# A change to a kernel

A Trainium2 kernel in Tile for eight cores. Each change is traced through the code before it is run; then its result is given, and at the end why.

## The inputs

From the reference program:

~~~python
D_MODEL = 1024
BATCH = 1
SEQ = 512
DEPTH = 2
N_A_LAYERS = DEPTH // 2
N_B_LAYERS = DEPTH - N_A_LAYERS
GDN_HEADS = 8
GDN_DK = 128
GDN_DV = 128
GDN_QK_WIDTH = GDN_HEADS * GDN_DK
GDN_V_WIDTH = GDN_HEADS * GDN_DV
GDN_CONV = 4
GDN_CHUNK = 64
GDN_IN_WIDTH = 2 * GDN_QK_WIDTH + 2 * GDN_V_WIDTH + 2 * GDN_HEADS
FOX_HEADS = 16
FOX_HD = 64
FOX_WIDTH = FOX_HEADS * FOX_HD
FOX_QBLOCK = 128
KV_WIDTH = 2 * FOX_WIDTH + FOX_HEADS
D_FF = int(math.ceil(8 * D_MODEL / 3 / 256) * 256)
RMS_EPS = 1e-6
kernel_name = "yoco_gdn_fox_hybrid"
_drawn_inputs = setup_float32
def setup_float32(seed: int = 0) -> dict:
    key = jax.random.key(0)
    ks = jax.random.split(key, 20)
    f32 = jnp.float32
    def w(k, shape, fan_in):
        return jax.random.normal(k, shape, f32) * (fan_in ** -0.5)
    def gain(k, shape):
        return 1.0 + 0.1 * jax.random.normal(k, shape, f32)
    x = jax.random.normal(ks[0], (BATCH, SEQ, D_MODEL), f32)
    a_init = jax.random.uniform(ks[9], (N_A_LAYERS, GDN_HEADS), f32, 1.0, 16.0)
    dt = jnp.exp(jax.random.uniform(ks[10], (N_A_LAYERS, GDN_HEADS), f32, math.log(1e-3), math.log(0.1)))
    return {
        "x": x,
        "pre_mix_norm": gain(ks[1], (DEPTH, D_MODEL)),
        "post_mix_norm": gain(ks[2], (DEPTH, D_MODEL)),
        "pre_ffn_norm": gain(ks[3], (DEPTH, D_MODEL)),
        "post_ffn_norm": gain(ks[4], (DEPTH, D_MODEL)),
        "w_ffn_in": w(ks[5], (DEPTH, D_MODEL, 2 * D_FF), D_MODEL),
        "w_ffn_out": w(ks[6], (DEPTH, D_FF, D_MODEL), D_FF),
        "gdn_w_in": w(ks[7], (N_A_LAYERS, D_MODEL, GDN_IN_WIDTH), D_MODEL),
        "gdn_conv": w(ks[8], (N_A_LAYERS, GDN_CONV, 2 * GDN_QK_WIDTH + GDN_V_WIDTH), GDN_CONV),
        "gdn_a_log": jnp.log(a_init),
        "gdn_dt_bias": dt + jnp.log(-jnp.expm1(-dt)),
        "gdn_out_norm": gain(ks[11], (N_A_LAYERS, GDN_DV)),
        "gdn_w_out": w(ks[12], (N_A_LAYERS, GDN_V_WIDTH, D_MODEL), GDN_V_WIDTH),
        "kv_norm": gain(ks[13], (D_MODEL,)),
        "w_kv": w(ks[14], (D_MODEL, KV_WIDTH), D_MODEL),
        "b_forget": 2.0 + 0.5 * jax.random.normal(ks[15], (FOX_HEADS,), f32),
        "fox_w_q": w(ks[16], (N_B_LAYERS, D_MODEL, FOX_WIDTH), D_MODEL),
        "fox_w_o": w(ks[17], (N_B_LAYERS, FOX_WIDTH, D_MODEL), FOX_WIDTH),
    }
def setup_float32(seed=0):
    import zlib
    import numpy as np
    out = dict(_drawn_inputs(seed))
    spreads = {}
    factors = {}
    for name, (base, spread) in spreads.items():
        noise = np.random.default_rng([zlib.crc32(name.encode()), seed]).standard_normal(out[name].shape)
        drawn = base * np.exp(spread * noise) if base else spread * noise
        out[name] = __import__('jax').numpy.asarray(drawn.astype(out[name].dtype))
    for name, factor in factors.items():
        out[name] = (out[name] * factor).astype(out[name].dtype)
    return out
def setup_inputs():
    return {k: jnp.asarray(v).astype(jnp.bfloat16) for k, v in setup_float32(0).items()}
~~~

## The kernel

This version passes the check below. Parts that the changes do not touch are left out, as marked.

~~~python
import math
import ml_dtypes
import numpy as np
import concourse.bass as bass
from concourse import mybir
CORES = [list(range(8))]
ALU = mybir.AluOpType
DepClass = mybir.DependencyClass
ACTF = mybir.ActivationFunctionType
AX = mybir.AxisListType.X
BF = mybir.dt.bfloat16
F32 = mybir.dt.float32
EPS = 1e-6
NEG = -1e30
LEVELS = [1, 2, 4, 8, 16, 32, 64]
FT = [(0, 128), (128, 128), (256, 96)]
def input_shard_spec():
    eight = ("core_a", "core_b", "hbm")
    return {
        "w_ffn_out": (None, eight, None),
        "gdn_a_log": (None, eight),
        "gdn_dt_bias": (None, eight),
        "b_forget": (eight,),
    }
# ... lines 25 to 34 left out
def kernel(tc, ins, outs):
    nc = tc.nc
    out = outs[0]
    PE, V, S, G, Q = nc.tensor, nc.vector, nc.scalar, nc.gpsimd, nc.sync
# ... lines 39 to 41 left out
    NB = cb_np.shape[1]
    with tc.sbuf_pool(name="sb", bufs=1) as pool, tc.sbuf_pool(name="wk", bufs=2) as work, tc.sbuf_pool(name="one", bufs=1) as one, tc.psum_pool(name="pa", bufs=4) as pa, tc.psum_pool(name="pb", bufs=4) as pb:
        def sb(name, shape, dt=BF):
            return pool.tile(shape, dt, name=name)
        def wk(tag, shape, dt=BF):
            return work.tile(shape, dt, name=tag, tag=tag)
        turn = [0]
        def bank(which=None, bf=False):
            if which is None:
                which = turn[0]
                turn[0] ^= 1
            shape, dt = ([128, 1024], BF) if bf else ([128, 512], F32)
            return (pb.tile(shape, dt, name="psb", tag="psb") if which else pa.tile(shape, dt, name="psa", tag="psa"))
        def bankb(which=None):
            return bank(which, True)
        xs = wk("hg", [128, 4, 1024])
        for b in range(4):
            Q.dma_start(out=xs[:, b, :], in_=ins["x"][0][b * 128:(b + 1) * 128])
        identt = sb("identt", [128, 128])
        S.dma_start(out=identt[:], in_=id_d[:, :])
        ident = identt[:]
        rows = sb("rows", [128, 128])
        S.dma_start(out=rows[0:16], in_=ins["pre_mix_norm"][:, :].rearrange("l (k p) -> (l k) p", p=128))
        pid = Q.partition_id()
        win = ins["gdn_w_in"][0].rearrange("(k p) c -> p k c", p=128)
        wqkvz = sb("wqkvz", [128, 8, 512])
        def load_w(j):
            Q.dma_start(out=wqkvz[:, :, j * 128:(j + 1) * 128], in_=win[:, :, bass.ds(pid * 128 + j * 1024, 128)])
        wba = sb("wba", [128, 8, 2])
        load_w(1)
        for j in range(2):
            Q.dma_start(out=wba[:, :, j:j + 1], in_=win[:, :, bass.ds(pid + 4096 + 8 * j, 1)])
        gsc = sb("gsc", [128, 2])
        Q.dma_start(out=gsc[:, 0:1], in_=ins["gdn_a_log"][:, :].partition_broadcast(128).rearrange("q a b -> q (a b)"))
        Q.dma_start(out=gsc[:, 1:2], in_=ins["gdn_dt_bias"][:, :].partition_broadcast(128).rearrange("q a b -> q (a b)"))
        rowc = sb("rowc", [16, 128])
        for j in (1, 0, 2):
            Q.dma_start(out=rowc[4 * j:4 * j + 4, :], in_=ins["gdn_conv"][0][:, bass.ds(pid * 128 + j * 1024, 128)])
        Q.dma_start(out=rowc[12:13], in_=ins["gdn_out_norm"][:, :])
        cb = sb("cb", [128, NB])
        Q.dma_start(out=cb[:], in_=cb_d[:, :])
        maskA = cb[:, 0:128]
        maskB = cb[:, 128:256]
        lmask = [cb[:, 256 + 64 * i:320 + 64 * i] for i in range(7)]
        o1 = 256 + 64 * 7
        m1t = cb[:, o1:o1 + 64]
        trib = cb[:, o1 + 64:o1 + 192]
        for j in (0, 2, 3):
            load_w(j)
        for i, nm in enumerate(["post_mix_norm", "pre_ffn_norm", "post_ffn_norm"]):
            Q.dma_start(out=rows[16 * i + 16:16 * i + 32], in_=ins[nm][:, :].rearrange("l (k p) -> (l k) p", p=128))
        Q.dma_start(out=rows[64:72], in_=ins["kv_norm"][:].rearrange("(k p) -> k p", p=128))
        bfg = sb("bfg", [128, 2])
        Q.dma_start(out=bfg[:], in_=ins["b_forget"][:].partition_broadcast(128))
        xq = sb("xq", [64, 1024])
        Q.dma_start(out=xq[:], in_=ins["x"][0][bass.ds(pid * 64, 64)])
        wout = one.tile([128, 8, 1024], BF, name="wout", tag="wo")
        Q.dma_start(out=wout[:], in_=ins["gdn_w_out"][0].rearrange("(k p) c -> p k c", p=128))
# ... lines 100 to 120 left out
        def order(after, before, cls=DepClass.NoSync):
            tc.add_manual_dep(after.ins, before.ins.name, mybir.DependencyInfo(cls, mybir.DependencyReason.DATA), reason="order")
        acts, tables = [], []
        def act(*a, **kw):
            i = S.activation(*a, **kw)
            if tables:
                order(i, tables[-1])
            acts.append(i)
            return i
        def table(name):
            t = S.preload_act_table_set(name)
            for i in acts:
                order(t, i)
            if tables:
                order(t, tables[-1])
            acts.clear()
            tables.append(t)
        LNEXP, SILU = "natural_log_exp_and_others", "silu_and_others"
# ... lines 139 to 142 left out
        eps = epst[:, 0:1]
        onesb_t = sb("onesb", [128, 128])
        V.memset(onesb_t[:], 1.0)
        onesb = onesb_t[:]
# ... lines 147 to 149 left out
        cpad = sb("cpad", [128, 3, 515])
        V.memset(cpad[:, :, 0:3], 0.0)
        normf = sb("normf", [128, 72], F32)
        def nbc(i):
            return normf[:, i * 8:i * 8 + 8].unsqueeze(2).to_broadcast([128, 8, 64])
        PRE_MIX, POST_MIX, PRE_FFN, POST_FFN, KVN = 0, 2, 4, 6, 8
        def v3(t):
            return t[:].rearrange("p (k t) -> p k t", k=8)
        def ch(i):
            return slice(i * 128, (i + 1) * 128)
        def all_gather(dst, src, pattern="R p k t -> S p k (R t)"):
            with tc.collective(replica_groups=CORES, shared_outs=[dst], sems=1) as cc:
                (s,) = cc.sems
                inc = cc.remote_dma_broadcast_einops(dst, src, remote_sem=s, repeat=pattern)
                cc.wait_inc(s, inc, acquire=[dst])
        def all_to_all(dst, src):
            with tc.collective(replica_groups=CORES, shared_outs=[dst], sems=1) as cc:
                (s,) = cc.sems
                inc = cc.remote_dma_broadcast_einops(dst, src, remote_sem=s, rearrange="R p S f -> S p R f")
                cc.wait_inc(s, inc, acquire=[dst])
        def tok3(ap):
            return ap.rearrange("p (r t) -> p r t", r=8)
        def half(t, s, which):
            return t.rearrange("p (n two s) -> p n two s", two=2, s=s)[:, :, which, :]
        def ns(ap, s):
            return ap.rearrange("p (n s) -> p n s", s=s)
        def bc128(c):
            return c.to_broadcast([128, 128])
        def colb(c):
            return c.unsqueeze(2).to_broadcast([128, 4, 128])
        zz = sb("zz", [128, 512])
# ... lines 181 to 185 left out
        def warm(n):
            for _ in range(n):
                w_ = bank(1)
                PE.matmul(w_[:], zz[:, 0:128], zz[:], start=True, stop=True)
        manual = tc.manual_schedule(engines={mybir.EngineType.PE, mybir.EngineType.Activation, mybir.EngineType.DVE})
        manual.__enter__()
        junk = [one.tile([128, 512], BF, name="junk%d" % i, tag="fs%d" % (3 + i)) for i in range(2)]
        hA = wk("hg", [128, 8, 512])
        ssx = sb("ssx", [128, 4, 4], F32)
        identft = sb("identf", [128, 128], F32)
        identf = identft[:]
        V.tensor_copy(identf, ident)
        T = [sb("T%d" % i, [128, 256]) for i in range(2)]
        X = [sb("X%d" % i, [128, 256]) for i in range(2)]
        def stats(b):
            act(junk[0][:], xs[:, b, 0:512], ACTF.Square, accum_out=ssx[:, 0, b:b + 1])
            V.tensor_tensor_reduce(junk[1][:], xs[:, b, 512:1024], xs[:, b, 512:1024], 1.0, 0.0, ALU.mult, ALU.add, ssx[:, 1, b:b + 1])
        def xpose(hf, tps):
            for b in (2 * hf, 2 * hf + 1):
                for k in range(8):
                    c0 = (k % 4) * 256 + (b % 2) * 128
                    PE.transpose(tps[k // 4][:, c0:c0 + 128], xs[:, b, ch(k)], ident)
        def evac(hf, tps):
            for k in (0, 5, 1, 6, 2, 7, 3, 4):
                src = tps[k // 4][:, (k % 4) * 256:(k % 4) * 256 + 256]
                dst = hA[:, k, hf * 256:hf * 256 + 256]
                if k < 5:
                    V.tensor_scalar(dst, src, normf[:, k:k + 1], None, ALU.mult)
                else:
                    act(dst, src, ACTF.Copy, scale=normf[:, k:k + 1])
        warm(5)
        nps = bankb(1)
        PE.transpose(nps[:, 0:16], rows[0:16, :], ident[0:16, 0:16])
        stats(0)
        V.tensor_copy(normf[:, 0:16], nps[:, 0:16])
        tps0 = [bankb(0) for _ in range(2)]
        xpose(0, tps0)
        stats(1)
        evac(0, tps0)
        tps1 = [bankb(0) for _ in range(2)]
        xpose(1, tps1)
        evac(1, tps1)
        stats(2)
        stats(3)
        rr = ssx[:, 2, :]
        V.tensor_tensor(rr, ssx[:, 0, :], ssx[:, 1, :], ALU.add)
        act(rr, rr, ACTF.Ln, bias=eps, scale=1.0 / 1024)
        act(rr, rr, ACTF.Exp, scale=-0.5)
        def proj(j, which):
            p_ = bank(which)
            def mms(ks):
                for k in ks:
                    PE.matmul(p_[:], wqkvz[:, k, ch(j)], hA[:, k, :], start=(k == 0), stop=(k == 7))
            return p_, mms
        kproj, kmm = proj(1, 0)
        kmm(range(8))
        cps_ = bankb(1)
        PE.transpose(cps_[:, 0:13], rowc[0:13, :], ident[0:13, 0:13])
        ctf = sb("ctf", [128, 13], F32)
        V.tensor_copy(ctf[:], cps_[:, 0:13])
        onf = ctf[:, 12:13]
        cdiag = sb("cdiag", [128, 12, 128])
        for j in (4, 5, 6, 7):
            V.tensor_scalar(cdiag[:, j, :], ident, ctf[:, j:j + 1], None, ALU.mult)
        for j in (0, 1, 2, 3, 8, 9, 10, 11):
            G.tensor_scalar(cdiag[:, j, :], ident, ctf[:, j:j + 1], None, ALU.mult)
        ba = bank(1)
        for j in range(4):
            for k in range(8):
                PE.matmul(ba[:, 2 * j:2 * j + 2], hA[:, k, ch(j)], wba[:, k, :], start=(k == 0), stop=(k == 7))
        qproj, qmm = proj(0, 1)
        qmm(range(4))
        rsp = bank(0)
        for i in range(4):
            PE.matmul(rsp[:, ch(i)], bc128(rr[:, i:i + 1]), identf, start=True, stop=True)
        rsb = sb("rsb", [128, 512], F32)
        act(rsb[:], rsp[:], ACTF.Copy)
        qmm(range(4, 8))
        gsf = sb("gsf", [128, 4], F32)
        V.tensor_copy(gsf[:, 0:2], gsc[:])
        act(gsf[:, 2:3], gsf[:, 0:1], ACTF.Exp)
        nega, dtb = gsf[:, 2:3], gsf[:, 1:2]
        bav = ba[:, 0:8].rearrange("p (j c) -> p c j", c=2)
        sm = sb("sm", [128, 18, 4], F32)
        vv = sm[:, 0:2, :]
        sp2 = sm[:, 2:4, :]
        spb, spa = sm[:, 2, :], sm[:, 3, :]
        g, lnb, beta, nG, eG, ekd, egl, be, Gc, Gb = [sm[:, i, :] for i in range(6, 16)]
        V.tensor_tensor(vv, bav, rr.unsqueeze(1).to_broadcast([128, 2, 4]), ALU.mult)
        V.tensor_scalar(vv[:, 0, :], vv[:, 0, :], -1.0, None, ALU.mult)
        V.tensor_scalar(vv[:, 1, :], vv[:, 1, :], dtb, None, ALU.add)
        act(sp2, vv, ACTF.Abs)
        act(sp2, sp2, ACTF.Exp, scale=-1.0)
        act(sp2, sp2, ACTF.Ln, bias=1.0)
        V.tensor_tensor(cpad[:, 1, 3:515], kproj[:], rsb[:], ALU.mult)
        trif = sb("trif", [128, 128], F32)
        V.tensor_copy(trif[:], trib)
        tri = trif[:]
        V.scalar_tensor_tensor(sp2, vv, 0.0, sp2, ALU.max, ALU.add)
        V.tensor_scalar(g, spa, nega, -1.0, ALU.mult, ALU.mult)
        V.tensor_scalar(lnb, spb, -1.0, None, ALU.mult)
        def conv(j, which):
            p_ = bank(which)
            for i in range(4):
                PE.matmul(p_[:], cdiag[:, 4 * j + i, :], cpad[:, j, i:i + 512], start=(i == 0), stop=(i == 3))
            return p_
        sg_ = {}
        def sig1(src, n):
            sg_[n] = (wk("sg_e", [128, 512], F32), wk("sg_s", [128, 512]))
            act(sg_[n][0][:], src, ACTF.Exp, scale=-1.0)
        def sig2(n):
            act(sg_[n][0][:], sg_[n][0][:], ACTF.Ln, bias=1.0)
        def sig3(n):
            act(sg_[n][1][:], sg_[n][0][:], ACTF.Exp, scale=-1.0)
            return sg_[n][1]
        convk = conv(1, 0)
        gps = bank(1)
        PE.matmul(gps[:, 0:4], tri, g, start=True, stop=True)
        PE.matmul(gps[:, 4:8], onesf, g, start=True, stop=True)
        V.tensor_tensor(Gb, gps[:, 0:4], lnb, ALU.add)
        V.tensor_scalar(nG, gps[:, 0:4], -1.0, None, ALU.mult)
        V.tensor_copy(Gc, gps[:, 0:4])
        V.tensor_tensor(ekd, gps[:, 4:8], nG, ALU.add)
        sig1(convk[:], "k")
        sig2("k")
        growb = bank(0)
        for i in range(4):
            PE.matmul(growb[:, ch(i)], bc128(Gb[:, i:i + 1]), identf, start=True, stop=False)
            PE.matmul(growb[:, ch(i)], ident, maskB, start=False, stop=True)
        sgk = sig3("k")
        ck = sb("cv1", [128, 512])
        V.tensor_tensor(ck[:], convk[:], sgk[:], ALU.mult)
        sqk = wk("sq", [128, 512])
        V.tensor_tensor(sqk[:], ck[:], ck[:], ALU.mult)
        g3 = bank(1)
        for i in range(4):
            PE.matmul(g3[:, ch(i)], bc128(Gc[:, i:i + 1]), identf, start=True, stop=False)
            PE.matmul(g3[:, ch(i)], ident, maskB, start=False, stop=True)
        decTb = sb("decTb", [128, 512])
        for i in range(4):
            act(decTb[:, ch(i)], growb[:, ch(i)], ACTF.Exp, bias=nG[:, i:i + 1])
        vproj, vmm = proj(2, 1)
        vmm(range(0, 4))
        V.tensor_tensor(cpad[:, 0, 3:515], qproj[:], rsb[:], ALU.mult)
        for i in range(2):
            for t in (T, X):
                V.tensor_copy(t[i][:].rearrange("p (i c) -> p i c", i=2), ident.unsqueeze(1).to_broadcast([128, 2, 128]))
        kn = bank(0)
        PE.matmul(kn[:], onesb, sqk[:], start=True, stop=True)
        vmm(range(4, 8))
        lnr = wk("lnr", [128, 512], F32)
        act(lnr[:], kn[:], ACTF.Ln, bias=eps)
        rnk = wk("rn", [128, 512])
        act(rnk[:], lnr[:], ACTF.Exp, scale=-0.5)
        kT = sb("kT", [128, 512])
        V.tensor_tensor(kT[:], ck[:], rnk[:], ALU.mult)
        convq = conv(0, 1)
        kkp = bank(0)
        for i in range(4):
            PE.matmul(kkp[:, ch(i)], kT[:, ch(i)], kT[:, ch(i)], start=True, stop=True)
        U = sb("U", [128, 512])
        for g2 in range(2):
            gs = slice(256 * g2, 256 * g2 + 256)
            V.tensor_tensor(U[:, gs], kkp[:, gs], decTb[:, gs], ALU.mult)
        V.tensor_tensor(cpad[:, 2, 3:515], vproj[:], rsb[:], ALU.mult)
        wps = {}
        def stepA_pe(li, j):
            s = LEVELS[li]
            wp = wps[j] = bank(0)
            for i in range(2):
                r_ = half(ident if s == 1 else T[j][:, ch(i)], s, 0)
                PE.matmul(ns(wp[:, i * 64:(i + 1) * 64], s), U[:, ch(2 * j + i)], r_, start=True, stop=True)
        def stepA_dve(li, j):
            s = LEVELS[li]
            wp = wps[j]
            if s == 1:
                w1 = wk("w1", [128, 128])
                V.tensor_tensor(w1[:].rearrange("p (i c) -> p i c", i=2), wp[:, 0:128].rearrange("p (i c) -> p i c", i=2),
                                lmask[0].unsqueeze(1).to_broadcast([128, 2, 64]), ALU.mult)
                V.tensor_tensor(half(T[j][:], 1, 0), half(T[j][:], 1, 0), w1[:].unsqueeze(2), ALU.add)
                return
            V.tensor_tensor(half(Ws[j][li - 1][:], s, 0).rearrange("p (i n) s -> p i n s", i=2), wp[:, 0:128].rearrange("p (i n s) -> p i n s", i=2, s=s),
                            ns(lmask[li], s).unsqueeze(1).to_broadcast([128, 2, 64 // s, s]), ALU.mult)
        def stepX1(j):
            x1 = wk("x1", [128, 128])
            V.tensor_tensor(x1[:].rearrange("p (i c) -> p i c", i=2), half(U[:, 256 * j:256 * j + 256], 1, 1).rearrange("p (i n) o -> p i (n o)", i=2),
                            m1t.unsqueeze(1).to_broadcast([128, 2, 64]), ALU.mult)
            V.tensor_tensor(half(X[j][:], 1, 1), half(X[j][:], 1, 1), x1[:].unsqueeze(2), ALU.add)
# ... lines 374 to 387 left out
        kd = sb("kd", [128, 4, 128])
        decT = sb("decT", [128, 512])
        eGr = sb("eGr", [128, 512])
        zs = sb("zs", [128, 512])
        gz = sb("gz", [128, 512])
        cq = sb("cv0", [128, 512])
        vT = sb("cv2", [128, 512])
        qT = sb("qT", [128, 512])
        qd = sb("qd", [128, 512])
        aqk = sb("aqk", [128, 512])
        h = {}
        def f_smalls():
            act(eG, gps[:, 0:4], ACTF.Exp)
            act(egl, gps[:, 4:8], ACTF.Exp)
            act(beta, lnb, ACTF.Exp)
            act(ekd, ekd, ACTF.Exp)
            act(be, Gb, ACTF.Exp)
        def f_grow2():
            grow2 = bank(1)
            for i in range(4):
                PE.matmul(grow2[:, ch(i)], bc128(Gc[:, i:i + 1]), identf, start=True, stop=True)
            act(eGr[:], grow2[:], ACTF.Exp)
            G.tensor_tensor(qd[:], qT[:], eGr[:], ALU.mult)
        def f_dec():
            for i in range(4):
                act(decT[:, ch(i)], g3[:, ch(i)], ACTF.Exp, bias=nG[:, i:i + 1])
        def f_qmul():
            V.tensor_tensor(cq[:], convq[:], sg_["q"][1][:], ALU.mult)
            h["sqq"] = wk("sq", [128, 512])
            G.tensor_tensor(h["sqq"][:], cq[:], cq[:], ALU.mult)
        def f_qn():
            h["qn"] = bank(1)
            PE.matmul(h["qn"][:], onesb, h["sqq"][:], start=True, stop=True)
        def f_qln():
            h["lnq"] = wk("lnr", [128, 512], F32)
            act(h["lnq"][:], h["qn"][:], ACTF.Ln, bias=eps)
        def f_qex():
            h["rnq"] = wk("rn", [128, 512])
            act(h["rnq"][:], h["lnq"][:], ACTF.Exp, scale=-0.5, bias=epst[:, 1:2])
        def f_qT():
            V.tensor_tensor(qT[:], cq[:], h["rnq"][:], ALU.mult)
        def f_qk():
            h["qk"] = bank(1)
            for i in range(4):
                PE.matmul(h["qk"][:, ch(i)], kT[:, ch(i)], qT[:, ch(i)], start=True, stop=True)
        def f_aqk():
            V.tensor_tensor(aqk[:], h["qk"][:], decT[:], ALU.mult)
        def f_ktp():
            h["ktp"] = bankb(1)
            for i in range(4):
                PE.transpose(h["ktp"][:, ch(i)], kT[:, ch(i)], ident)
        def k3():
            return h["ktp"][:, 0:512].rearrange("p (i d) -> p i d", i=4)
        def f_rhsk():
            for i in range(4):
                act(rhs[:, i, 0:128], h["ktp"][:, ch(i)], ACTF.Copy, scale=be[:, i:i + 1])
        def f_kd():
            for i in range(4):
                act(kd[:, i, :], h["ktp"][:, ch(i)], ACTF.Copy, scale=ekd[:, i:i + 1])
        def f_cv(a, b):
            def f():
                if a == 0:
                    h["cv"] = bank(1)
                for i in range(a, b):
                    PE.matmul(h["cv"][:], cdiag[:, 8 + i, :], cpad[:, 2, i:i + 512], start=(i == 0), stop=(i == 3))
            return f
        def f_vmul():
            V.tensor_tensor(vT[:], h["cv"][:], sg_["v"][1][:], ALU.mult)
        def f_vtp():
            h["vtp"] = bankb(1)
            for i in range(4):
                PE.transpose(h["vtp"][:, ch(i)], vT[:, ch(i)], ident)
        def f_rhsv():
            V.tensor_tensor(rhs[:, :, 128:256], h["vtp"][:, 0:512].rearrange("p (i d) -> p i d", i=4), colb(beta), ALU.mult)
        def f_z(a, b):
            def f():
                if a == 0:
                    h["z"] = proj(3, 1)
                h["z"][1](range(a, b))
            return f
        def f_zs():
            V.tensor_tensor(zs[:], h["z"][0][:], rsb[:], ALU.mult)
        def f_gz():
            G.tensor_tensor(gz[:], zs[:], sg_["z"][1][:], ALU.mult)
        mid = {
            (0, 0): [lambda: sig1(convq[:], "q"), lambda: sig2("q")],
            (0, 1): [lambda: sig3("q"), f_qmul],
            (1, 0): [f_smalls],
            (1, 1): [lambda: sig1(h["cv"][:], "v")],
            (2, 0): [lambda: sig2("v")],
            (2, 1): [f_qln],
            (3, 0): [f_qex],
            (3, 1): [f_qT],
            (4, 0): [lambda: sig3("v"), f_vmul],
            (4, 1): [f_zs],
            (5, 0): [f_aqk],
            (5, 1): [f_rhsv],
        }
        pe_at = {
            (0, 1): [f_cv(0, 2)],
            (1, 0): [f_cv(2, 4)],
            (1, 1): [f_ktp],
            (2, 0): [f_qn, f_z(0, 1)],
            (2, 1): [f_z(1, 3)],
            (3, 0): [f_z(3, 5)],
            (3, 1): [f_z(5, 6)],
            (4, 0): [f_qk, f_z(6, 7)],
            (4, 1): [f_z(7, 8), f_vtp],
            (5, 0): [f_grow2],
        }
        late = {
            (1, 1): [f_dec],
            (2, 1): [f_rhsk],
            (3, 1): [f_kd],
            (5, 0): [lambda: sig1(zs[:], "z")],
            (5, 1): [lambda: sig2("z")],
            (6, 0): [lambda: sig3("z"), f_gz],
        }
        mid[(4, 1)] = []
        mid[(5, 0)] = [f_zs, f_aqk]
        def run(tab, key):
            for f in tab.get(key, []):
                f()
        stepA_pe(0, 0)
        stepA_pe(0, 1)
        stepA_dve(0, 0)
        run(mid, (0, 0))
        stepX1(0)
        run(pe_at, (0, 0))
        stepA_pe(1, 0)
        stepA_dve(0, 1)
        run(mid, (0, 1))
        stepX1(1)
        run(pe_at, (0, 1))
        for li in range(1, 7):
            for j in range(2):
                stepA_dve(li, j)
                if j == 0:
                    stepA_pe(li, 1)
                elif li < 6:
                    stepA_pe(li + 1, 0)
                run(mid, (li, j))
                stepB(li, j)
                run(pe_at, (li, j))
                run(late, (li, j))
        wu = sb("wu", [128, 4, 256])
        MT = sb("MT", [128, 2, 128])
# ... lines 535 to 553 left out
        def mt(j):
            c = 1 + j
            mp = bank(0)
            PE.matmul(mp[:, 0:128], wu[:, c, 0:128], kd[:, c, :], start=True, stop=True)
            V.scalar_tensor_tensor(MT[:, j, :], ident, egl[:, c:c + 1], mp[:, 0:128], ALU.mult, ALU.subtract)
        def qeff(lo, hi):
            qp = bank(0)
            for i in range(lo, hi):
                PE.matmul(qp[:, ch(i)], wu[:, i, 0:128], aqk[:, ch(i)], start=True, stop=True)
            V.tensor_tensor(qe[:, 128 * lo:128 * hi], qd[:, 128 * lo:128 * hi], qp[:, 128 * lo:128 * hi], ALU.subtract)
# ... lines 564 to 607 left out
        manual.__exit__(None, None, None)
        def warm_on(src, n):
            for _ in range(n):
                w_ = bank()
                PE.matmul(w_[:], zz[:, 0:128], src, start=True, stop=True)
        SEGS = [(0, 6), (6, 2)]
        def out_proj(o_, w_, name):
# ... lines 615 to 624 left out
            return segs
        def sumsq(segs, extra=None):
            ss = bank()
            for t, c0, n in segs:
# ... lines 629 to 634 left out
            return ss
        def scaled(dst, segs, w):
            for t, c0, n in segs:
                V.tensor_tensor(dst[:, c0 * 64:(c0 + n) * 64].rearrange("p (k t) -> p k t", k=n), t[:, 0:n * 64].rearrange("p (k t) -> p k t", k=n),
                                w[:, c0:c0 + n].unsqueeze(2).to_broadcast([128, n, 64]), ALU.mult)
        def rs_of(ss, out_, dt):
            ln = wk("ln64", [128, 65], F32)[:, 0:64]
            act(ln[:], ss[:, 0:64], ACTF.Ln, bias=eps, scale=1.0 / 1024)
            act(out_, ln[:], ACTF.Exp, scale=-0.5)
        def b64(t, n=8):
            return t.unsqueeze(1).to_broadcast([128, n, 64])
        def wbc(t):
            return t.unsqueeze(2).to_broadcast([128, 8, 64])
        def nw(i):
            return normf[:, i * 8:i * 8 + 8]
        class Next:
            pass
        def chain(xin, xw0, segs, wpost, wboth, name, early=False):
# ... lines 653 to 663 left out
            R = 65 if early else 64
            rgt = one.tile([128, 520], F32, name="rg", tag="rg")
# ... lines 666 to 678 left out
            def send_r(r_):
                incs.append(cc.remote_dma_broadcast_einops(n.rg, r_, remote_sem=cc.sems[len(parts)], repeat="R p t -> S p R t"))
# ... lines 681 to 697 left out
            for hf, (k0, k1) in enumerate(parts):
                cc.wait_inc(cc.sems[hf], incs[hf], acquire=[n.hT[:, k0:k1, :]])
            fwp = one.tile([128, 512], F32, name="fw", tag="fw")
            scaled(fwp, segs, wpost)
# ... lines 702 to 716 left out
        def ffn(l, nx, extra=None, gap=None):
            hT, rb = nx.hT, nx.rb
            ac = one.tile([128, 3, 512], BF, name="act", tag="act")
            ps = [[bank(0), bank(1)] for _ in FT]
            def mms(m, gu, ks):
                f0, fn = FT[m]
                off = 352 * gu
                for k in ks:
                    i = PE.matmul(ps[m][gu][0:fn, :], wgu[l][:, k, off + f0:off + f0 + fn], hT[:, k, :], start=(k == 0), stop=(k == 7))
                return i
# ... lines 727 to 735 left out
            def omm(c, ms):
                if c not in outs_:
                    outs_[c] = bank()
                for m in ms:
                    fn = FT[m][1]
                    PE.matmul(outs_[c][:], w2[l][0:fn, m, c * 128:(c + 1) * 128], ac[0:fn, m, :], start=(m == 0), stop=(m == 2))
# ... lines 742 to 759 left out
            PIECES = [(0, 2), (2, 2), (4, 2), (6, 1), (7, 1)]
            fs = [one.tile([128, 8, 64 * n], BF, name="fs%d" % pc, tag="fs%d" % pc) for pc, (_, n) in enumerate(PIECES)]
            fr = [one.tile([128, 8, 64 * n], BF, name="fr%d" % pc, tag="fr%d" % pc) for pc, (_, n) in enumerate(PIECES)]
# ... lines 763 to 803 left out
        wo = one.tile([128, 8, 1024], BF, name="wo", tag="wo")
        order(Q.dma_start(out=wo[:], in_=ins["fox_w_o"][0].rearrange("(k p) c -> p k c", p=128)), first, DepClass.Sync)
# ... lines 806 to 812 left out
        kp, qp2 = bank(0), bank(1)
        def kq(p_, w_, ks):
            for k in ks:
                PE.matmul(p_[:], w_[:, k, :], hB[:, k, :], start=(k == 0), stop=(k == 7))
# ... lines 817 to 848 left out
        def vmm_(js):
            for j in js:
                for k in range(8):
                    PE.matmul(vps[j // 2][:, ch(j % 2)], hB[:, k, ch(j)], wv_[:, k, :], start=(k == 0), stop=(k == 7))
# ... lines 853 to 877 left out
        sps, tps, pts, pvs, ons, otps = {}, {}, {}, {}, {}, {}
        def at_scores(u):
            h, i = seq[u]
            n = 128 * (i + 1)
            sp = sps[u] = bank(0)
            PE.matmul(sp[:, 0:n], qa[h][:, ch(i)], ka[h][:, 0:n], start=True, stop=False)
            PE.matmul(sp[:, ch(i)], ident, maskA, start=False, stop=True)
        def at_max(u):
            n = 128 * (seq[u][1] + 1)
            V.tensor_reduce(mx[:, u:u + 1], sps[u][:, 0:n], AX, ALU.min)
        def at_exp(u):
            n = 128 * (seq[u][1] + 1)
            pn = wk("pn", [128, 512])
            act(pn[:, 0:n], sps[u][:, 0:n], ACTF.Exp, scale=-1.0, bias=mx[:, u:u + 1])
            pts[u] = pn
        def at_tp(u):
            i = seq[u][1]
            tps[u] = bankb(1)
            for j in range(i + 1):
                PE.transpose(tps[u][:, ch(j)], pts[u][:, ch(j)], ident)
# ... lines 898 to 905 left out
        def at_pv(u):
            h, i = seq[u]
            if h == 0:
                pvs[i] = bank(1)[:, 0:130].rearrange("p (h c) -> p h c", h=2)
            for j in range(i + 1):
                PE.matmul(pvs[i][:, h, :], pts[u][:, ch(j)], va[:, j, h, :], start=(j == 0), stop=(j == i))
        def at_norm(i):
            ons[i] = wk("on", [128, 128])
            rec = sums[:, 2 * i:2 * i + 2]
            V.reciprocal(rec, pvs[i][:, :, 64])
            V.tensor_tensor(ons[i][:].rearrange("p (h c) -> p h c", h=2), pvs[i][:, :, 0:64], rec.unsqueeze(2).to_broadcast([128, 2, 64]), ALU.mult)
        def at_back(i):
            otps[i] = bankb(1)
            PE.transpose(otps[i][:, 0:128], ons[i][:], ident)
        def at_of(i):
            act(of[:, ch(i)], otps[i][:, 0:128], ACTF.Copy)
        def va_(js):
            for j in js:
                act(va[:, j, :, 0:64], vps[j // 2][:, ch(j % 2)].rearrange("p (h c) -> p h c", h=2), ACTF.Copy, scale=rc[:, j:j + 1])
# ... lines 925 to 958 left out
        x3T = sb("x3T", [128, 512])
        def backT(dst, src, ks):
            for k in ks:
                a, kk = k // 4, k % 4
                PE.transpose(dst[64 * a:64 * a + 64, ch(kk)], src[:, k * 64:(k + 1) * 64], ident)
        def keep_x3():
            xb = wk("fwb", [128, 512])
            V.tensor_copy(xb[:], n3.x[:])
            xt = bankb(1)
            backT(xt, xb, range(8))
            act(x3T[:], xt[:, 0:512], ACTF.Copy)
        fB, _ = ffn(1, n3, None, keep_x3)
# ... lines 971 to 975 left out
        for t, c0, n in fB:
# ... lines 977 to 1000 left out
~~~

## The check

Each version is built for the chip and then run in the instruction-level simulator with its race detector on. The run must end, and the outputs must be finite and agree with the reference within bounds. A version can fail by a data race, a semaphore race, a deadlock, NaN or inf, wrong values, a read of memory that it has not written, or a refusal by the build. The simulator fills memory that was never written with NaN and refuses most reads of bytes that still belong to an earlier tile. Tile gives a tile its slot at its first write; tiles of one tag take their slots in the order in which the code first writes them, while other ready work may be reordered; a deadlock over slots is found when the kernel is built.

## Change 1, to the kernel above

~~~diff
--- before.py
+++ after.py
@@ -69,15 +69,15 @@
             Q.dma_start(out=wqkvz[:, :, j * 128:(j + 1) * 128], in_=win[:, :, bass.ds(pid * 128 + j * 1024, 128)])
         wba = sb("wba", [128, 8, 2])
         load_w(1)
+        rowc = sb("rowc", [16, 128])
+        for j in (1, 0, 2):
+            Q.dma_start(out=rowc[4 * j:4 * j + 4, :], in_=ins["gdn_conv"][0][:, bass.ds(pid * 128 + j * 1024, 128)])
+        Q.dma_start(out=rowc[12:13], in_=ins["gdn_out_norm"][:, :])
         for j in range(2):
             Q.dma_start(out=wba[:, :, j:j + 1], in_=win[:, :, bass.ds(pid + 4096 + 8 * j, 1)])
         gsc = sb("gsc", [128, 2])
         Q.dma_start(out=gsc[:, 0:1], in_=ins["gdn_a_log"][:, :].partition_broadcast(128).rearrange("q a b -> q (a b)"))
         Q.dma_start(out=gsc[:, 1:2], in_=ins["gdn_dt_bias"][:, :].partition_broadcast(128).rearrange("q a b -> q (a b)"))
-        rowc = sb("rowc", [16, 128])
-        for j in (1, 0, 2):
-            Q.dma_start(out=rowc[4 * j:4 * j + 4, :], in_=ins["gdn_conv"][0][:, bass.ds(pid * 128 + j * 1024, 128)])
-        Q.dma_start(out=rowc[12:13], in_=ins["gdn_out_norm"][:, :])
         cb = sb("cb", [128, NB])
         Q.dma_start(out=cb[:], in_=cb_d[:, :])
         maskA = cb[:, 0:128]
@@ -197,6 +197,9 @@
         V.tensor_copy(identf, ident)
         T = [sb("T%d" % i, [128, 256]) for i in range(2)]
         X = [sb("X%d" % i, [128, 256]) for i in range(2)]
+        for i in range(2):
+            for t in (T, X):
+                G.tensor_copy(t[i][:].rearrange("p (i c) -> p i c", i=2), ident.unsqueeze(1).to_broadcast([128, 2, 128]))
         def stats(b):
             act(junk[0][:], xs[:, b, 0:512], ACTF.Square, accum_out=ssx[:, 0, b:b + 1])
             V.tensor_tensor_reduce(junk[1][:], xs[:, b, 512:1024], xs[:, b, 512:1024], 1.0, 0.0, ALU.mult, ALU.add, ssx[:, 1, b:b + 1])
@@ -214,53 +217,75 @@
                 else:
                     act(dst, src, ACTF.Copy, scale=normf[:, k:k + 1])
         warm(5)
+        tps0 = [bankb(0) for _ in range(2)]
+        tps1 = [bankb(0) for _ in range(2)]
+        def xpose_b(b, tps):
+            for k in range(8):
+                c0 = (k % 4) * 256 + (b % 2) * 128
+                PE.transpose(tps[k // 4][:, c0:c0 + 128], xs[:, b, ch(k)], ident)
+        rr = ssx[:, 2, :]
+        def rscale(hf):
+            h_ = slice(2 * hf, 2 * hf + 2)
+            V.tensor_tensor(rr[:, h_], ssx[:, 0, h_], ssx[:, 1, h_], ALU.add)
+        def rexp(hf):
+            h_ = slice(2 * hf, 2 * hf + 2)
+            act(rr[:, h_], rr[:, h_], ACTF.Ln, bias=eps, scale=1.0 / 1024)
+            act(rr[:, h_], rr[:, h_], ACTF.Exp, scale=-0.5)
+        def rrow(hf):
+            p_ = bank(1)
+            for i in range(2):
+                PE.matmul(p_[:, ch(i)], bc128(rr[:, 2 * hf + i:2 * hf + i + 1]), identf, start=True, stop=True)
+            return p_
+        rsb = sb("rsb", [128, 512], F32)
+        hs = [slice(0, 256), slice(256, 512)]
+        xpose_b(0, tps0)
+        stats(0)
         nps = bankb(1)
         PE.transpose(nps[:, 0:16], rows[0:16, :], ident[0:16, 0:16])
-        stats(0)
         V.tensor_copy(normf[:, 0:16], nps[:, 0:16])
-        tps0 = [bankb(0) for _ in range(2)]
-        xpose(0, tps0)
+        xpose_b(1, tps0)
         stats(1)
+        rscale(0)
+        rexp(0)
         evac(0, tps0)
-        tps1 = [bankb(0) for _ in range(2)]
-        xpose(1, tps1)
+        xpose_b(2, tps1)
+        xpose_b(3, tps1)
+        stats(2)
+        rs0 = rrow(0)
+        act(rsb[:, hs[0]], rs0[:, 0:256], ACTF.Copy)
         evac(1, tps1)
-        stats(2)
-        stats(3)
-        rr = ssx[:, 2, :]
-        V.tensor_tensor(rr, ssx[:, 0, :], ssx[:, 1, :], ALU.add)
-        act(rr, rr, ACTF.Ln, bias=eps, scale=1.0 / 1024)
-        act(rr, rr, ACTF.Exp, scale=-0.5)
-        def proj(j, which):
-            p_ = bank(which)
-            def mms(ks):
-                for k in ks:
-                    PE.matmul(p_[:], wqkvz[:, k, ch(j)], hA[:, k, :], start=(k == 0), stop=(k == 7))
-            return p_, mms
-        kproj, kmm = proj(1, 0)
-        kmm(range(8))
+        kps = [bank(0), bank(0)]
+        def kproj(hf):
+            for k in range(8):
+                PE.matmul(kps[hf][:, 0:256], wqkvz[:, k, ch(1)], hA[:, k, hs[hf]], start=(k == 0), stop=(k == 7))
+        kproj(0)
         cps_ = bankb(1)
         PE.transpose(cps_[:, 0:13], rowc[0:13, :], ident[0:13, 0:13])
         ctf = sb("ctf", [128, 13], F32)
         V.tensor_copy(ctf[:], cps_[:, 0:13])
+        stats(3)
+        rscale(1)
         onf = ctf[:, 12:13]
         cdiag = sb("cdiag", [128, 12, 128])
-        for j in (4, 5, 6, 7):
+        for j in (4, 5):
+            act(cdiag[:, j, :], ident, ACTF.Copy, scale=ctf[:, j:j + 1])
+        rexp(1)
+        for j in (6, 7):
             V.tensor_scalar(cdiag[:, j, :], ident, ctf[:, j:j + 1], None, ALU.mult)
-        for j in (0, 1, 2, 3, 8, 9, 10, 11):
+        for j in (0, 1, 2, 3):
             G.tensor_scalar(cdiag[:, j, :], ident, ctf[:, j:j + 1], None, ALU.mult)
+        trif = sb("trif", [128, 128], F32)
+        G.tensor_copy(trif[:], trib)
+        tri = trif[:]
+        for j in (8, 9, 10, 11):
+            G.tensor_scalar(cdiag[:, j, :], ident, ctf[:, j:j + 1], None, ALU.mult)
+        kproj(1)
+        V.tensor_tensor(cpad[:, 1, 3:259], kps[0][:, 0:256], rsb[:, hs[0]], ALU.mult)
+        rs1 = rrow(1)
         ba = bank(1)
         for j in range(4):
             for k in range(8):
                 PE.matmul(ba[:, 2 * j:2 * j + 2], hA[:, k, ch(j)], wba[:, k, :], start=(k == 0), stop=(k == 7))
-        qproj, qmm = proj(0, 1)
-        qmm(range(4))
-        rsp = bank(0)
-        for i in range(4):
-            PE.matmul(rsp[:, ch(i)], bc128(rr[:, i:i + 1]), identf, start=True, stop=True)
-        rsb = sb("rsb", [128, 512], F32)
-        act(rsb[:], rsp[:], ACTF.Copy)
-        qmm(range(4, 8))
         gsf = sb("gsf", [128, 4], F32)
         V.tensor_copy(gsf[:, 0:2], gsc[:])
         act(gsf[:, 2:3], gsf[:, 0:1], ACTF.Exp)
@@ -271,83 +296,112 @@
         sp2 = sm[:, 2:4, :]
         spb, spa = sm[:, 2, :], sm[:, 3, :]
         g, lnb, beta, nG, eG, ekd, egl, be, Gc, Gb = [sm[:, i, :] for i in range(6, 16)]
-        V.tensor_tensor(vv, bav, rr.unsqueeze(1).to_broadcast([128, 2, 4]), ALU.mult)
-        V.tensor_scalar(vv[:, 0, :], vv[:, 0, :], -1.0, None, ALU.mult)
-        V.tensor_scalar(vv[:, 1, :], vv[:, 1, :], dtb, None, ALU.add)
-        act(sp2, vv, ACTF.Abs)
-        act(sp2, sp2, ACTF.Exp, scale=-1.0)
-        act(sp2, sp2, ACTF.Ln, bias=1.0)
-        V.tensor_tensor(cpad[:, 1, 3:515], kproj[:], rsb[:], ALU.mult)
-        trif = sb("trif", [128, 128], F32)
-        V.tensor_copy(trif[:], trib)
-        tri = trif[:]
-        V.scalar_tensor_tensor(sp2, vv, 0.0, sp2, ALU.max, ALU.add)
-        V.tensor_scalar(g, spa, nega, -1.0, ALU.mult, ALU.mult)
-        V.tensor_scalar(lnb, spb, -1.0, None, ALU.mult)
+        sg_ = {}
         def conv(j, which):
             p_ = bank(which)
             for i in range(4):
                 PE.matmul(p_[:], cdiag[:, 4 * j + i, :], cpad[:, j, i:i + 512], start=(i == 0), stop=(i == 3))
             return p_
-        sg_ = {}
-        def sig1(src, n):
-            sg_[n] = (wk("sg_e", [128, 512], F32), wk("sg_s", [128, 512]))
-            act(sg_[n][0][:], src, ACTF.Exp, scale=-1.0)
+        def convh(hf):
+            p_ = bank(0)
+            for i in range(4):
+                PE.matmul(p_[:, 0:256], cdiag[:, 4 + i, :], cpad[:, 1, i + 256 * hf:i + 256 * hf + 256], start=(i == 0), stop=(i == 3))
+            return p_
+        def sig1(src, n, w=512):
+            sg_[n] = (wk("sg_e", [128, 512], F32)[:, 0:w], wk("sg_s", [128, 512])[:, 0:w])
+            act(sg_[n][0], src, ACTF.Exp, scale=-1.0)
         def sig2(n):
-            act(sg_[n][0][:], sg_[n][0][:], ACTF.Ln, bias=1.0)
+            act(sg_[n][0], sg_[n][0], ACTF.Ln, bias=1.0)
         def sig3(n):
-            act(sg_[n][1][:], sg_[n][0][:], ACTF.Exp, scale=-1.0)
+            act(sg_[n][1], sg_[n][0], ACTF.Exp, scale=-1.0)
             return sg_[n][1]
-        convk = conv(1, 0)
+        ck = sb("cv1", [128, 512])
+        kT = sb("kT", [128, 512])
+        sqk = wk("sq", [128, 512])
+        rnk = wk("rn", [128, 512])
+        lnr = wk("lnr", [128, 512], F32)
+        U = sb("U", [128, 512])
+        decTb = sb("decTb", [128, 512])
+        def kmul(hf, cv):
+            V.tensor_tensor(ck[:, hs[hf]], cv[:, 0:256], sg_["k%d" % hf][1], ALU.mult)
+            V.tensor_tensor(sqk[:, hs[hf]], ck[:, hs[hf]], ck[:, hs[hf]], ALU.mult)
+        def knorm_pe(hf):
+            p_ = bank(0)
+            PE.matmul(p_[:, 0:256], onesb, sqk[:, hs[hf]], start=True, stop=True)
+            return p_
+        def knorm(hf, p_):
+            act(lnr[:, hs[hf]], p_[:, 0:256], ACTF.Ln, bias=eps)
+            act(rnk[:, hs[hf]], lnr[:, hs[hf]], ACTF.Exp, scale=-0.5)
+        def kfin(hf):
+            V.tensor_tensor(kT[:, hs[hf]], ck[:, hs[hf]], rnk[:, hs[hf]], ALU.mult)
+        def kk_pe(hf):
+            p_ = bank(0)
+            for i in range(2):
+                c_ = ch(2 * hf + i)
+                PE.matmul(p_[:, ch(i)], kT[:, c_], kT[:, c_], start=True, stop=True)
+            return p_
+        def u_of(hf, p_):
+            V.tensor_tensor(U[:, hs[hf]], p_[:, 0:256], decTb[:, hs[hf]], ALU.mult)
+        def grow_pe(src, hf, which):
+            p_ = bank(which)
+            for i in range(2):
+                PE.matmul(p_[:, ch(i)], bc128(src[:, 2 * hf + i:2 * hf + i + 1]), identf, start=True, stop=False)
+                PE.matmul(p_[:, ch(i)], ident, maskB, start=False, stop=True)
+            return p_
+        def dec_of(dst, p_, hf):
+            for i in range(2):
+                act(dst[:, ch(2 * hf + i)], p_[:, ch(i)], ACTF.Exp, bias=nG[:, 2 * hf + i:2 * hf + i + 1])
+        def proj(j, which):
+            p_ = bank(which)
+            def mms(ks):
+                for k in ks:
+                    PE.matmul(p_[:], wqkvz[:, k, ch(j)], hA[:, k, :], start=(k == 0), stop=(k == 7))
+            return p_, mms
+        cv0 = convh(0)
+        sig1(cv0[:, 0:256], "k0", 256)
+        act(rsb[:, hs[1]], rs1[:, 0:256], ACTF.Copy)
+        V.tensor_tensor(vv, bav, rr.unsqueeze(1).to_broadcast([128, 2, 4]), ALU.mult)
+        V.tensor_scalar(vv[:, 0, :], vv[:, 0, :], -1.0, None, ALU.mult)
+        V.tensor_scalar(vv[:, 1, :], vv[:, 1, :], dtb, None, ALU.add)
+        V.tensor_tensor(cpad[:, 1, 259:515], kps[1][:, 0:256], rsb[:, hs[1]], ALU.mult)
+        act(sp2, vv, ACTF.Abs)
+        sig2("k0")
+        act(sp2, sp2, ACTF.Exp, scale=-1.0)
+        sig3("k0")
+        act(sp2, sp2, ACTF.Ln, bias=1.0)
+        cv1 = convh(1)
+        kmul(0, cv0)
+        V.scalar_tensor_tensor(sp2, vv, 0.0, sp2, ALU.max, ALU.add)
+        V.tensor_scalar(g, spa, nega, -1.0, ALU.mult, ALU.mult)
+        V.tensor_scalar(lnb, spb, -1.0, None, ALU.mult)
+        sig1(cv1[:, 0:256], "k1", 256)
+        sig2("k1")
+        kn0 = knorm_pe(0)
         gps = bank(1)
         PE.matmul(gps[:, 0:4], tri, g, start=True, stop=True)
         PE.matmul(gps[:, 4:8], onesf, g, start=True, stop=True)
+        knorm(0, kn0)
+        sig3("k1")
         V.tensor_tensor(Gb, gps[:, 0:4], lnb, ALU.add)
         V.tensor_scalar(nG, gps[:, 0:4], -1.0, None, ALU.mult)
         V.tensor_copy(Gc, gps[:, 0:4])
         V.tensor_tensor(ekd, gps[:, 4:8], nG, ALU.add)
-        sig1(convk[:], "k")
-        sig2("k")
-        growb = bank(0)
-        for i in range(4):
-            PE.matmul(growb[:, ch(i)], bc128(Gb[:, i:i + 1]), identf, start=True, stop=False)
-            PE.matmul(growb[:, ch(i)], ident, maskB, start=False, stop=True)
-        sgk = sig3("k")
-        ck = sb("cv1", [128, 512])
-        V.tensor_tensor(ck[:], convk[:], sgk[:], ALU.mult)
-        sqk = wk("sq", [128, 512])
-        V.tensor_tensor(sqk[:], ck[:], ck[:], ALU.mult)
-        g3 = bank(1)
-        for i in range(4):
-            PE.matmul(g3[:, ch(i)], bc128(Gc[:, i:i + 1]), identf, start=True, stop=False)
-            PE.matmul(g3[:, ch(i)], ident, maskB, start=False, stop=True)
-        decTb = sb("decTb", [128, 512])
-        for i in range(4):
-            act(decTb[:, ch(i)], growb[:, ch(i)], ACTF.Exp, bias=nG[:, i:i + 1])
-        vproj, vmm = proj(2, 1)
-        vmm(range(0, 4))
+        gb0 = grow_pe(Gb, 0, 1)
+        kfin(0)
+        kmul(1, cv1)
+        dec_of(decTb, gb0, 0)
+        kk0 = kk_pe(0)
+        kn1 = knorm_pe(1)
+        gb1 = grow_pe(Gb, 1, 1)
+        knorm(1, kn1)
+        u_of(0, kk0)
+        dec_of(decTb, gb1, 1)
+        kfin(1)
+        kk1 = kk_pe(1)
+        qproj, qmm = proj(0, 1)
+        qmm(range(8))
+        u_of(1, kk1)
         V.tensor_tensor(cpad[:, 0, 3:515], qproj[:], rsb[:], ALU.mult)
-        for i in range(2):
-            for t in (T, X):
-                V.tensor_copy(t[i][:].rearrange("p (i c) -> p i c", i=2), ident.unsqueeze(1).to_broadcast([128, 2, 128]))
-        kn = bank(0)
-        PE.matmul(kn[:], onesb, sqk[:], start=True, stop=True)
-        vmm(range(4, 8))
-        lnr = wk("lnr", [128, 512], F32)
-        act(lnr[:], kn[:], ACTF.Ln, bias=eps)
-        rnk = wk("rn", [128, 512])
-        act(rnk[:], lnr[:], ACTF.Exp, scale=-0.5)
-        kT = sb("kT", [128, 512])
-        V.tensor_tensor(kT[:], ck[:], rnk[:], ALU.mult)
-        convq = conv(0, 1)
-        kkp = bank(0)
-        for i in range(4):
-            PE.matmul(kkp[:, ch(i)], kT[:, ch(i)], kT[:, ch(i)], start=True, stop=True)
-        U = sb("U", [128, 512])
-        for g2 in range(2):
-            gs = slice(256 * g2, 256 * g2 + 256)
-            V.tensor_tensor(U[:, gs], kkp[:, gs], decTb[:, gs], ALU.mult)
-        V.tensor_tensor(cpad[:, 2, 3:515], vproj[:], rsb[:], ALU.mult)
         wps = {}
         def stepA_pe(li, j):
             s = LEVELS[li]
@@ -402,19 +456,35 @@
             act(beta, lnb, ACTF.Exp)
             act(ekd, ekd, ACTF.Exp)
             act(be, Gb, ACTF.Exp)
+        def f_g3():
+            h["g3"] = [grow_pe(Gc, hf, 1) for hf in range(2)]
+        def f_cq(a, b):
+            def f():
+                if a == 0:
+                    h["cq"] = bank(1)
+                for i in range(a, b):
+                    PE.matmul(h["cq"][:], cdiag[:, i, :], cpad[:, 0, i:i + 512], start=(i == 0), stop=(i == 3))
+            return f
+        def f_vp(a, b):
+            def f():
+                if a == 0:
+                    h["v"] = proj(2, 1)
+                h["v"][1](range(a, b))
+            return f
+        def f_cpv():
+            V.tensor_tensor(cpad[:, 2, 3:515], h["v"][0][:], rsb[:], ALU.mult)
         def f_grow2():
-            grow2 = bank(1)
+            h["g2"] = bank(1)
             for i in range(4):
-                PE.matmul(grow2[:, ch(i)], bc128(Gc[:, i:i + 1]), identf, start=True, stop=True)
-            act(eGr[:], grow2[:], ACTF.Exp)
-            G.tensor_tensor(qd[:], qT[:], eGr[:], ALU.mult)
-        def f_dec():
-            for i in range(4):
-                act(decT[:, ch(i)], g3[:, ch(i)], ACTF.Exp, bias=nG[:, i:i + 1])
+                PE.matmul(h["g2"][:, ch(i)], bc128(Gc[:, i:i + 1]), identf, start=True, stop=True)
+        def f_eGr():
+            act(eGr[:], h["g2"][:], ACTF.Exp)
+        def f_dec(hf):
+            return lambda: dec_of(decT, h["g3"][hf], hf)
         def f_qmul():
-            V.tensor_tensor(cq[:], convq[:], sg_["q"][1][:], ALU.mult)
+            V.tensor_tensor(cq[:], h["cq"][:], sg_["q"][1], ALU.mult)
             h["sqq"] = wk("sq", [128, 512])
-            G.tensor_tensor(h["sqq"][:], cq[:], cq[:], ALU.mult)
+            V.tensor_tensor(h["sqq"][:], cq[:], cq[:], ALU.mult)
         def f_qn():
             h["qn"] = bank(1)
             PE.matmul(h["qn"][:], onesb, h["sqq"][:], start=True, stop=True)
@@ -426,6 +496,7 @@
             act(h["rnq"][:], h["lnq"][:], ACTF.Exp, scale=-0.5, bias=epst[:, 1:2])
         def f_qT():
             V.tensor_tensor(qT[:], cq[:], h["rnq"][:], ALU.mult)
+            G.tensor_tensor(qd[:], qT[:], eGr[:], ALU.mult)
         def f_qk():
             h["qk"] = bank(1)
             for i in range(4):
@@ -438,12 +509,12 @@
                 PE.transpose(h["ktp"][:, ch(i)], kT[:, ch(i)], ident)
         def k3():
             return h["ktp"][:, 0:512].rearrange("p (i d) -> p i d", i=4)
-        def f_rhsk():
-            for i in range(4):
-                act(rhs[:, i, 0:128], h["ktp"][:, ch(i)], ACTF.Copy, scale=be[:, i:i + 1])
-        def f_kd():
-            for i in range(4):
-                act(kd[:, i, :], h["ktp"][:, ch(i)], ACTF.Copy, scale=ekd[:, i:i + 1])
+        k3t = sb("k3t", [128, 512])
+        def f_k3():
+            act(k3t[:], h["ktp"][:, 0:512], ACTF.Copy)
+            kv = k3t[:].rearrange("p (i d) -> p i d", i=4)
+            G.tensor_tensor(kd[:], kv, colb(ekd), ALU.mult)
+            G.tensor_tensor(rhs[:, :, 0:128], kv, colb(be), ALU.mult)
         def f_cv(a, b):
             def f():
                 if a == 0:
@@ -452,7 +523,7 @@
                     PE.matmul(h["cv"][:], cdiag[:, 8 + i, :], cpad[:, 2, i:i + 512], start=(i == 0), stop=(i == 3))
             return f
         def f_vmul():
-            V.tensor_tensor(vT[:], h["cv"][:], sg_["v"][1][:], ALU.mult)
+            V.tensor_tensor(vT[:], h["cv"][:], sg_["v"][1], ALU.mult)
         def f_vtp():
             h["vtp"] = bankb(1)
             for i in range(4):
@@ -468,43 +539,45 @@
         def f_zs():
             V.tensor_tensor(zs[:], h["z"][0][:], rsb[:], ALU.mult)
         def f_gz():
-            G.tensor_tensor(gz[:], zs[:], sg_["z"][1][:], ALU.mult)
+            G.tensor_tensor(gz[:], zs[:], sg_["z"][1], ALU.mult)
         mid = {
-            (0, 0): [lambda: sig1(convq[:], "q"), lambda: sig2("q")],
-            (0, 1): [lambda: sig3("q"), f_qmul],
-            (1, 0): [f_smalls],
-            (1, 1): [lambda: sig1(h["cv"][:], "v")],
-            (2, 0): [lambda: sig2("v")],
-            (2, 1): [f_qln],
-            (3, 0): [f_qex],
-            (3, 1): [f_qT],
-            (4, 0): [lambda: sig3("v"), f_vmul],
-            (4, 1): [f_zs],
-            (5, 0): [f_aqk],
-            (5, 1): [f_rhsv],
+            (0, 0): [f_smalls, f_dec(0)],
+            (0, 1): [f_dec(1)],
+            (1, 1): [f_eGr],
+            (2, 0): [f_cpv],
+            (3, 0): [f_qmul],
+            (4, 1): [f_qT, f_vmul],
+            (5, 0): [f_zs],
+            (5, 1): [f_aqk],
+            (6, 0): [f_rhsv],
         }
         pe_at = {
-            (0, 1): [f_cv(0, 2)],
-            (1, 0): [f_cv(2, 4)],
-            (1, 1): [f_ktp],
-            (2, 0): [f_qn, f_z(0, 1)],
-            (2, 1): [f_z(1, 3)],
-            (3, 0): [f_z(3, 5)],
-            (3, 1): [f_z(5, 6)],
-            (4, 0): [f_qk, f_z(6, 7)],
-            (4, 1): [f_z(7, 8), f_vtp],
-            (5, 0): [f_grow2],
+            (0, 0): [f_ktp, f_cq(0, 2)],
+            (0, 1): [f_cq(2, 4), f_grow2],
+            (1, 0): [f_vp(4, 6)],
+            (1, 1): [f_vp(6, 8)],
+            (2, 0): [f_cv(0, 2)],
+            (2, 1): [f_cv(2, 4), f_z(0, 1)],
+            (3, 0): [f_qn, f_z(1, 3)],
+            (3, 1): [f_z(3, 5)],
+            (4, 0): [f_z(5, 7)],
+            (4, 1): [f_z(7, 8), f_qk, f_vtp],
         }
         late = {
-            (1, 1): [f_dec],
-            (2, 1): [f_rhsk],
-            (3, 1): [f_kd],
+            (0, 1): [f_k3],
+            (1, 0): [lambda: sig1(h["cq"][:], "q")],
+            (1, 1): [lambda: sig2("q")],
+            (2, 0): [lambda: sig3("q")],
+            (2, 1): [lambda: sig1(h["cv"][:], "v")],
+            (3, 0): [lambda: sig2("v"), f_qln],
+            (3, 1): [f_qex],
+            (4, 0): [lambda: sig3("v")],
             (5, 0): [lambda: sig1(zs[:], "z")],
             (5, 1): [lambda: sig2("z")],
             (6, 0): [lambda: sig3("z"), f_gz],
         }
-        mid[(4, 1)] = []
-        mid[(5, 0)] = [f_zs, f_aqk]
+        f_g3()
+        f_vp(0, 4)()
         def run(tab, key):
             for f in tab.get(key, []):
                 f()
@@ -519,6 +592,7 @@
         run(mid, (0, 1))
         stepX1(1)
         run(pe_at, (0, 1))
+        run(late, (0, 1))
         for li in range(1, 7):
             for j in range(2):
                 stepA_dve(li, j)
~~~

### Trace

**Step 1. Hunks in order.**
- Loads: the `rowc` DMAs on Q move ahead of those of `wba` and `gsc`.
- T/X: the identity copies go from V to G, much earlier.
- Front: `tps0` and `tps1` are both made early; `rrow(hf)` replaces `rsp`; `kps` is two psa tiles, 256 columns each; `cdiag` work is spread over ACT, V and G; `trif` moves to G.
- k path: `convh`, `kmul`, `knorm`, `kk_pe` and `u_of` work on token halves; `sig1` takes a width.
- `g3`, the q convolution and the v projection become fillers `f_g3`, `f_cq`, `f_vp`, `f_cpv`.
- `k3t` is a new SBUF tile (1 KiB per partition); G forms `kd` and half of `rhs`.
- Tables `mid`, `pe_at`, `late` are rewritten; `run(late, (0, 1))` is added.

**Step 2. Loads and T/X.** `rowc` rows 0-11 and 12 are all still written, and the only read is `rowc[0:13]`. For T and X, G reads `ident` and writes bf16 SBUF. No PSUM operand is involved, which matters because the Trainium skill's PSUM page bars GpSimd from PSUM. All four tiles are written before `stepA_dve` and `stepX1` read them, and Tile tracks those edges.

**Step 3. Do the transposes still fill what evac reads?** `xpose_b(b, tps)` writes column `(k % 4) * 256 + (b % 2) * 128`. For b=0, k=0 it is tile 0, columns 0:128; for b=1, k=0, 128:256; for b=3, k=7, tile 1, 896:1024. `evac` reads 256 columns from `(k % 4) * 256`, after both blocks of its half. The `normf` copy precedes `evac` on V. Complete.

**Step 4. Row scales.** `rscale(0)` follows `stats(0)` and `stats(1)`; `rscale(1)` follows `stats(3)`. `rrow(hf)` uses columns 2hf and 2hf+1 of `rr`, after the matching `rexp`. Its two matmuls are single-instruction groups in disjoint columns, so the second `start=True` clears bits only and leaves the first data. `rsb` is filled as 0:256 from `rs0` and 256:512 from `rs1`.

**Step 5. Does half a convolution read unwritten `cpad`?** `convh(0)` reads `i : i+256`, at most column 258. The memset wrote 0:3 and the first multiply wrote 3:259. `convh(1)` reads 256..514; the second multiply writes 259:515 before it. `cdiag` 4, 5 come from ACT, 6, 7 from V, all after `ctf`. Covered exactly.

**Step 6. psa slots (four).** Numbering from `tps0`: A1, A2 tps0; A3, A4 tps1; A5, A6 kps; A7 cv0; A8 cv1; A9 kn0; A10 kk0; A11 kn1; A12 kk1; A13, A14, A15 `wps`.
- A5 needs A1: read by `evac(0)`, earlier.
- A7, A8 need tps1: read by `evac(1)`, earlier.
- A9 needs kps[0], A10 needs kps[1]: both `cpad` multiplies are earlier.
- A11 needs cv0 (`sig1`, `kmul(0)`), A12 needs cv1 (`kmul(1)`): earlier.
- A13 needs kn0 (`knorm(0)`), A14 kk0 (`u_of(0)`), A15 kn1, the next kk1.

Every last reader stands before the reuse. `stepB` is partly left out; its banks are not traced.

**Step 7. psb slots (four).** Five warm tiles, then nps B6, rs0 B7, cps B8, rs1 B9, ba B10, gps B11, gb0 B12, gb1 B13, qproj B14. B10 needs nps (copied), B11 rs0, B12 cps, B13 rs1, B14 ba (read into `vv`). All earlier.

Then `f_g3` takes B15 and B16. At B15 gps is still held: `f_smalls`, which reads `gps[:, 0:4]` and `gps[:, 4:8]`, is written later, at `mid[(0, 0)]`. Can this lock? ACT's work ahead of `f_smalls` ends with `dec_of(decTb, gb1, 1)`, which needs only finished PE output and `nG`. `f_smalls` itself needs gps, `lnb`, `ekd`, `Gb`, all from V work behind gps. So ACT reaches it without PE, and gps is released.

Does the build accept a release written later than B15 and B16? The version before had the same distance: gps, g3, vproj, convq, then `h["cv"]` at `pe_at[(0, 1)]`, while `f_smalls` stood at `mid[(1, 0)]`. That version passes the check, and the present chain has no cycle.

**Step 8. psb in the loop.** gb0 and gb1 are both read ahead of B16 and B17 (v). B18 ktp needs qproj, read by the `cpad[:, 0]` multiply. B19 cq needs g3[0], read by `f_dec(0)` at mid (0,0). B20 g2 needs g3[1], read by `f_dec(1)` at mid (0,1), just ahead. B21 cv: v is read by `f_cpv` at mid (2,0), ahead of `f_cv` in pe_at (2,0). B22 z: ktp is read by `f_k3` at late (0,1). B23 qn: cq is read by `sig1`, and by `f_qmul` at mid (3,0). B24 qk: g2 is read by `f_eGr`. B25 vtp: cv is read by `f_vmul` at mid (4,1). No reader of the loop tiles comes late.

**Step 9. Producers before consumers in the tables.** q: cq complete at (0,1), sigmoid late (1,0) to (2,0), multiply mid (3,0), `f_qn` pe_at (3,0), `f_qln` late (3,0), `f_qex` late (3,1), `f_qT` mid (4,1), `f_qk` the same step. v: projection complete pe_at (1,1), `f_cpv` (2,0), convolution complete (2,1), sigmoid to late (4,0), `f_vmul` (4,1), `f_vtp`, `f_rhsv` (6,0). z: last matmul (4,1), `f_zs` (5,0), `sig1` late (5,0). `eGr` is written at (1,1), before G's `qd` at (4,1). `f_ktp` runs in pe_at (0,0), before `f_k3`, and the new `run(late, (0, 1))` does call it. Each key is visited.

**Step 10. Work tags with two slots.** `sg_e` and `sg_s` order: k0, k1, q, v, z. q reuses k0, whose `sg_s` is read by `kmul(0)`; v reuses k1, read by `kmul(1)`; z's `sg_s` at late (6,0) reuses q's, read at mid (3,0). `sq`, `rn`, `lnr` each hold one k and one q tile. No conflict.

**Step 11. Accumulation bits.** Could interleaving spoil split groups? `f_cq(0, 2)`/`f_cq(2, 4)`, `f_vp` and `f_z` each own a bank across steps, so another group's `start` cannot clear their bits. In `grow_pe`, group i=0 ends before i=1 clears.

**Step 12. New operands.** `f_k3` copies PSUM to `k3t` on ACT; G then reads only SBUF: `k3t`, `ekd`, `be`. Both scalars were exponentiated by `f_smalls` earlier, and the bf16 copy of bf16 transposes loses nothing. `rhs` columns 0:128 from G and 128:256 from V are disjoint. V multiplies take at most one PSUM input and start at partition 0. SBUF growth is 1 KiB; the total cannot be formed.

**Step 13. Removed names.** `convk`, `convq`, `growb`, `g3`, `kkp`, `vproj`, `rsp` have no printed use left; `proj`, `sg_`, `rsb`, `trif` are defined before use.

**Step 14. Weighing.** No fault was found. The riskiest new point is gps, still held when g3[0] is written; ACT's `f_smalls`, independent of that write, closes it. Forecast: the version should pass, the remaining doubt lying in `stepB` and the space total.

Verdict before the run: it passes the check (chance of passing: 87 in 100).

### Result

The version passed the check.

## Why change 1 passed

A near version read memory that it had not written, or went out of bounds:

~~~text
concourse.bass_interp.WorkerFailure: Worker process crashed during simulation: 1 (exit code 1), 2 (exit code 1), 3 (exit code 1), 4 (exit code 1), 5 (exit code 1), 6 (exit code 1), 7 (exit code 1), 8 (exit code 1)
Worker 1 raised RuntimeError: Attempt to read data for sbuf tensor T0_213 (id: 48) accessed memory that's uninitialized
(The other workers' errors are in this exception's `raised`, and on stderr.)
~~~

From that version to this one:

~~~diff
--- before.py
+++ after.py
@@ -198,4 +198,7 @@
         T = [sb("T%d" % i, [128, 256]) for i in range(2)]
         X = [sb("X%d" % i, [128, 256]) for i in range(2)]
+        for i in range(2):
+            for t in (T, X):
+                G.tensor_copy(t[i][:].rearrange("p (i c) -> p i c", i=2), ident.unsqueeze(1).to_broadcast([128, 2, 128]))
         def stats(b):
             act(junk[0][:], xs[:, b, 0:512], ACTF.Square, accum_out=ssx[:, 0, b:b + 1])
@@ -472,9 +475,9 @@
             V.tensor_tensor(cpad[:, 2, 3:515], h["v"][0][:], rsb[:], ALU.mult)
         def f_grow2():
-            grow2 = bank(1)
+            h["g2"] = bank(1)
             for i in range(4):
-                PE.matmul(grow2[:, ch(i)], bc128(Gc[:, i:i + 1]), identf, start=True, stop=True)
-            act(eGr[:], grow2[:], ACTF.Exp)
-            G.tensor_tensor(qd[:], qT[:], eGr[:], ALU.mult)
+                PE.matmul(h["g2"][:, ch(i)], bc128(Gc[:, i:i + 1]), identf, start=True, stop=True)
+        def f_eGr():
+            act(eGr[:], h["g2"][:], ACTF.Exp)
         def f_dec(hf):
             return lambda: dec_of(decT, h["g3"][hf], hf)
@@ -494,4 +497,5 @@
         def f_qT():
             V.tensor_tensor(qT[:], cq[:], h["rnq"][:], ALU.mult)
+            G.tensor_tensor(qd[:], qT[:], eGr[:], ALU.mult)
         def f_qk():
             h["qk"] = bank(1)
@@ -540,4 +544,5 @@
             (0, 0): [f_smalls, f_dec(0)],
             (0, 1): [f_dec(1)],
+            (1, 1): [f_eGr],
             (2, 0): [f_cpv],
             (3, 0): [f_qmul],
~~~

The easiest break was the identity seed of `T` and `X`. The change removes `V.tensor_copy(t[i][:]...` from its old place. With `s == 1`, `stepA_pe` takes `ident`, so the first reader of `T[0]` is `stepA_dve(0, 0)`: its add into `half(T[j][:], 1, 0)` reads the same elements it writes. The new `G.tensor_copy(...)` loop, before `stats`, fills all four tiles, bf16 SBUF to SBUF, and Tile orders Pool ahead of V.

The near version lacks that loop and prints no other initialising write of `T`. Its message names `T0`, which pins the buffer; that `stepA_dve(0, 0)` is the reader is likely, since no instruction is named. The rule, that unwritten memory may as a rule not be read, comes from the check.

A second order is also corrected. The near `f_grow2` issued `G.tensor_tensor(qd[:], qT[:], eGr[:], ALU.mult)` at `pe_at` (0, 1), but `f_qT` first writes `qT` at `mid` (4, 1). Alone, that would likely be a second unwritten read (not run). Here `qd` follows `qT` inside `f_qT`, and `f_eGr` at (1, 1) writes `eGr` first.

`gps` is still held when g3[0] is written, which is safe because `f_smalls` on ACT waits for nothing from that write.

On a chip. No chip run of this version is shown, and a pass in the simulator leaves that open.

The trace in hindsight. The forecast was right. Step 2 decided it against the near version's fault: it places the four Pool writes before `stepA_dve` and `stepX1`. Step 9 places `qd` at (4, 1), with `f_qT`, and `eGr` at (1, 1) before it. Step 7 closes the slot question; the psb count of steps 7 and 8 (gps B11, g3 B15 and B16, vtp B25) agrees with the printed code, as long as `stepB`, which is not printed, takes no psb tile.

No step's conclusion proves false here. Two wordings do: step 6 calls `stepB` partly left out, though no line of its body is printed, and step 7 counts `gps` and `lnb` as V work behind gps, though PE writes `gps` and `lnb` is written ahead of it.

Step 6 leaves the banks of `stepB` open, and step 12 the SBUF total, both because lines are left out. Step 7 leans partly on the earlier version for the build's acceptance, beside its own chain. The pass settles that this build accepts the slots and the space.

To carry over. When an in-place update's initialising copy is moved to another engine, check that the new copy exists for every tile and precedes the first read-modify-write. When a filler is moved earlier in a schedule table, check every operand it reads, including those of the Pool instruction it carries.
